# A change to a kernel

A Trainium2 kernel in raw Bass. Each change is traced through the code before it is run; then its result is given, and at the end why.

## The inputs

From the reference program:

~~~python
D_MODEL = 1024
BATCH = 1
SEQ = 512
DEPTH = 2
CHUNK = 64
Q_BLOCK = 128
HEAD_DIM = 64
HEADS_FOX = 6
HEADS_SB = 5
HEADS_DSA = 5
IDX_HEADS = 8
IDX_DIM = 64
DSA_TOPK_MAX = 256
D_FF = 4 * D_MODEL
PLE_DIM = 256
ROPE_THETA = 10000.0
LN_EPS = 1e-5
N_BRANCH = 3
NEG = -1e30
DEEPNORM_ALPHA = (2 * DEPTH) ** 0.25
DEEPNORM_BETA = (8 * DEPTH) ** -0.25
W_FOX = HEADS_FOX * HEAD_DIM
W_SB = HEADS_SB * HEAD_DIM
W_DSA = HEADS_DSA * HEAD_DIM
IN_SPLITS = (W_FOX, W_FOX, W_FOX, HEADS_FOX,
             W_SB, W_SB, W_SB,
             W_DSA, HEAD_DIM, HEAD_DIM,
             IDX_HEADS * IDX_DIM, IDX_DIM, IDX_HEADS,
             N_BRANCH * D_MODEL)
C_IN = sum(IN_SPLITS)
D_NSA = 512
D_LRU = 512
D_CONV = 512
D_MIX = D_NSA + D_LRU + D_CONV
N_HEADS = D_NSA // HEAD_DIM
N_KV = 2
N_REP = N_HEADS // N_KV
KV_W = N_KV * HEAD_DIM
L_CMP = 32
S_CMP = 16
CMP_HIDDEN = 256
L_SLC = 64
K_SEL = 16
WINDOW = 512
LRU_BLOCKS = 8
LRU_BLOCK_W = D_LRU // LRU_BLOCKS
LRU_CONV = 4
def setup_inputs(seed=0):
    out = dict(first_inputs(seed))
    for name, value in second_inputs(seed + 1).items():
        if name != "x":
            out[name + "_2"] = value
    return out
def setup_inputs(seed=0):
    import zlib
    import numpy as np
    out = dict(_drawn_inputs(seed))
    spreads = {}
    factors = {'b_forget': 2.748,
     'norm_g_2': 3.154,
     'b_gate_2': 22.011,
     'cmp_pos_2': 8.0,
     'lru_b_a_2': 25.983,
     'lru_b_i_2': 8.0,
     'conv_dw_b_2': 5.063,
     'conv_ln_g_2': 8.0,
     'conv_ln_b_2': 8.0,
     'final_g_2': 8.051,
     'lru_conv_b_2': 2.795}
    for name, (base, spread) in spreads.items():
        noise = np.random.default_rng([zlib.crc32(name.encode()), seed]).standard_normal(out[name].shape)
        drawn = base * np.exp(spread * noise) if base else spread * noise
        out[name] = __import__('jax').numpy.asarray(drawn.astype(out[name].dtype))
    for name, factor in factors.items():
        out[name] = (out[name] * factor).astype(out[name].dtype)
    return out
~~~

## The kernel

This version passes the check below. Parts that the changes do not touch are left out, as marked.

~~~python
from contextlib import ExitStack
import math
import numpy as np
import concourse.bass as bass
from concourse import mybir
F32 = mybir.dt.float32
F32R = mybir.dt.float32r
BF16 = mybir.dt.bfloat16
I32 = mybir.dt.int32
ALU = mybir.AluOpType
ACT = mybir.ActivationFunctionType
AX = mybir.AxisListType.X
P = 128
SEQ = 512
D = 1024
KT = D // P
QB = SEQ // P
HD = 64
SLOTS = 4
DEPTH = 2
NEG = -1e30
MARK = -3e38
ALPHA = (2 * DEPTH) ** 0.25
# ... lines 24 to 30 left out
A_UP = A_GATE + 3 * KT
A_OUT = A_UP + KT
A_PLE = A_OUT + KT
A_FFN = A_PLE + 2
A_PG = A_FFN + 64
A_UNITS = A_PG + KT
assert A_UNITS % SLOTS == 0
A_GROUPS = A_UNITS // SLOTS
# ... lines 39 to 52 left out
PA_G1, PA_B1, PA_G2, PA_B2, PA_BF, PA_N = 0, 8, 16, 24, 32, 33
# ... lines 54 to 59 left out
B_OUTL, B_OUTC, B_OUTN = 48, 52, 56
# ... lines 61 to 63 left out
CONV_K, LRU_K = 31, 4
UC_W, UP_W = CONV_K - 1 + SEQ, LRU_K - 1 + SEQ
# ... lines 66 to 68 left out
PB_G, PB_BG, PB_BA, PB_BI, PB_LAM, PB_LCW, PB_LCB = 0, 8, 9, 13, 17, 21, 37
# ... lines 70 to 74 left out
def plan(nc, ctx):
    S = Plan()
    S.nc = nc
    base = -(-nc.sbuf_base // 64) * 64
    def at(name, shape, dt, kb):
        return nc.alloc_sbuf_tensor_at(name, shape, dt, offset=base + int(kb * 1024))
    W = KT * P
    WK = 187.75
    S.raw = [at(f"w_raw{s}", [P, W], F32, 4 * s) for s in range(SLOTS)]
    S.wh = [at(f"w_hi{s}", [P, W], F32R, 16 + 4 * s) for s in range(SLOTS)]
    S.wl = [at(f"w_lo{s}", [P, W], F32R, 32 + 4 * s) for s in range(SLOTS)]
    S.xh = at("x_hi", [P, KT * SEQ], F32R, 48)
    S.xl = at("x_lo", [P, KT * SEQ], F32R, 64)
    S.gates = at("gates", [P, 3 * KT * SEQ], F32, 80)
    S.ml = at("merged_lo", [P, KT * SEQ], F32R, 80)
    S.plep = at("ple_proj", [P, KT * SEQ], F32, 80)
    S.qkv = at("proj", [P, A_NPROJ * SEQ], F32, 96)
    S.t = at("ln_in", [P, KT * SEQ], F32, 96)
    S.yacc = at("ffn_sum", [P, KT * SEQ], F32, 96)
    S.praw = at("p_raw", [P, 2 * SEQ], F32, 112)
    S.ph = at("p_hi", [P, 2 * SEQ], F32R, 116)
    S.pl = at("p_lo", [P, 2 * SEQ], F32R, 120)
    S.r = [at(f"idx_relu{e}", [P, SEQ], F32, 96 + 2 * e) for e in range(2)]
    S.sacc = at("idx_sum", [P, 9 * P], F32, 100)
    S.nz = [at(f"neg_abs{e}", [P, n], F32, kb) for e, n, kb in ((0, 3 * P, WK + 16.5), (1, SEQ, 128))]
    S.score = at("idx_score", [P, 9 * P], F32, 140)
# ... lines 101 to 106 stand in the diff
    S.cos = at("cos", [P, SEQ], F32, 178)
    S.sin = at("sin", [P, SEQ], F32, 180)
    S.con = at("constants", [P, C_N], F32, 182)
    S.ones = at("ones", [P, P], F32, 185.75)
    S.negones = at("neg_ones", [P, P], F32, 186.25)
    S.idb = at("ident_bf", [P, P], BF16, 186.75)
    S.causb = at("causal_bf", [P, P], BF16, 187)
    S.strictb = at("strict_bf", [P, P], BF16, 187.25)
    S.chunkb = at("chunk_bf", [P, P], BF16, 187.5)
    S.wk = [at(f"work{n}", [P, SEQ], F32, WK + 2 * n) for n in range(8)]
    S.sp = at("softplus_sum", [P, 11 * P], F32, WK + 6)
    S.stk_w = at("stick_weights", [P, 10 * P], F32, WK + 11.5)
    S.c = at("log_f_sum", [P, SEQ], F32, WK + 16)
# ... lines 120 to 123 left out
    S.prmA = small("params_a", DEPTH * PA_N)
    S.cur = small("params_cur", PA_N)
    S.nm = [small(f"neg_max{e}", 1) for e in range(4)]
    S.top = [small(f"top8_{b}", 8) for b in range(3)]
    S.tick = small("tick", 32)
    S.eps = small("ln_eps", 1)
    S.res = at("residual", [P, KT * SEQ], F32, 80)
    S.q = at("b_q", [P, 4 * SEQ], F32, 96)
    S.kv = {n: at(f"b_{n}", [P, SEQ], F32, 104 + 2 * i) for i, n in enumerate(("kc", "ks", "kw", "vc", "vs", "vw", "gl"))}
    S.vbd = at("cmp_values", [P, 2 * 4 * HD], F32, 110)
    S.vtok = {"s": at("b_vs_tok", [P, SEQ], F32, 174.75), "w": at("b_vw_tok", [P, SEQ], F32, 112)}
    S.gate = at("b_gate_tok", [P, QB * 3 * B_HEADS], F32, 116)
    S.cm = at("cmp_norm", [P, 2 * QB * B_HEADS], F32, 116.5)
    S.mnh, S.mnl = at("nsa_hi", [P, 4 * SEQ], F32R, 142), at("nsa_lo", [P, 4 * SEQ], F32R, 118)
    S.zl, S.zc, S.zn = (at(f"silu_z_{n}", [P, 4 * SEQ], F32, 118 + 8 * i) for i, n in enumerate(("lru", "conv", "nsa")))
    S.uc = at("glu_out", [P, 4 * UC_W], F32, 142)
    S.cpt = at("cmp_turned", [P, 2 * SEQ], F32, 150.5)
    S.cacc = at("conv_sum", [P, 4 * SEQ], F32, 150.5)
    S.up = at("lru_in", [P, 4 * UP_W], F32, 158.5)
    S.la = at("lru_log_a", [P, 4 * SEQ], F32, 158.5)
    S.xc = at("lru_conv", [P, 4 * SEQ], F32, 166.75)
    S.xch, S.xcl = at("lru_conv_hi", [P, 4 * SEQ], F32R, 142), at("lru_conv_lo", [P, 4 * SEQ], F32R, 158.5)
    S.hkh, S.hkl = (at(f"cmp_hid_k_{n}", [P, 2 * NB2], F32R, 176.75 + d) for n, d in (("hi", 0), ("lo", 0.5)))
    S.kcb = at("cmp_keys", [P, HD], F32, 177.75)
    S.blk = [at(f"cmp_blocks_{n}", [P, 16 * NB2], F32, WK + kb) for kb, n in ((4, "k"), (0, "v"))]
    S.blkl = [at(f"cmp_blocks_{n}_lo", [P, 16 * NB2], F32R, WK + kb) for kb, n in ((4, "k"), (0, "v"))]
    S.blkh = [at(f"cmp_blocks_{n}_hi", [P, 16 * NB2], F32R, kb) for kb, n in ((122, "k"), (118, "v"))]
    S.lri, S.lrt = at("lru_i", [P, 4 * SEQ], F32, 142), at("lru_tmp", [P, 4 * SEQ], F32, 166.75)
    S.lnsq = [S.kv["vc"], S.kv["vw"], S.kv["kc"], S.wk[1]]
    S.lnstd = S.kv["vw"]
    S.unh, S.unl = at("un_hi", [P, 4 * SEQ], F32R, WK + 8), at("un_lo", [P, 4 * SEQ], F32R, 150.5)
    S.hvh, S.hvl = at("cmp_hid_v_hi", [P, SEQ], F32R, WK + 2), at("cmp_hid_v_lo", [P, SEQ], F32R, 104)
    S.pos = at("positions", [P, SEQ], I32, 166.75)
    S.tab = [at(f"angle{n}", [P, SEQ], F32, 118 + 2 * n) for n in range(4)]
    S.prmB = at("params_b", [P, SEQ], F32, WK + 16)
    S.cmask = small("cmp_mask", QB * 32)
    S.curB = small("params_b_cur", PB_N)
    S.lam = [small(f"lam{n}", 4) for n in range(5)]
    S.rg2, S.rs2 = small("gate_inv", 2), small("row_sums", 4)
    S.eps2, S.halfpi, S.tiny = small("rms_eps", 1), small("half_pi", 1), small("tiny", 1)
    S.ps = [nc.alloc_psum_tensor(f"bank{n}", [P, SEQ], F32) for n in range(8)]
    S.X = S.ps[4:]
    S.cmx, S.csum = ([S.X[3][:, 256 + 32 * n + 16 * h:256 + 32 * n + 16 * h + 16] for h in range(2)] for n in range(2))
    def sem(name):
        return ctx.enter_context(nc.semaphore(name))
    def ring(name):
        return [sem(f"{name}{s}") for s in range(SLOTS)]
    S.raw_landed, S.hi_ready, S.lo_ready = ring("raw_landed"), ring("hi_ready"), ring("lo_ready")
    S.unit_done, S.bank_free = ring("unit_done"), ring("bank_free")
    S.sem = sem
    S.con_landed = sem("con_landed")
    S.x_landed = ring("x_landed")
    S.x_ready = sem("x_ready")
    S.scaled = sem("scaled")
    S.rot_ready = sem("rot_ready")
    S.rope_done = sem("rope_done")
    S.vt_ready = sem("vt_ready")
    S.vt_done = sem("vt_done")
    S.logf_in = sem("logf_in")
    S.logf_out = sem("logf_out")
    S.idx_ready = sem("idx_ready")
    S.relu_done = sem("relu_done")
    S.idx_acc = sem("idx_acc")
    S.mask_ready = sem("mask_ready")
    S.fox_staged = sem("fox_staged")
    S.fox_aug = sem("fox_aug")
    S.stk_z = sem("stk_z")
    S.stk_na = sem("stk_na")
    S.stk_ln = sem("stk_ln")
    S.stk_sp = sem("stk_sp")
# ... lines 194 to 196 left out
    S.stk_oev = sem("stk_oev")
    S.ot_ready = sem("ot_ready")
    S.ot_hi = sem("ot_hi")
# ... lines 200 to 206 stand in the diff
    S.ln_d = sem("ln_d")
    S.norm_sq = sem("norm_sq")
    S.norm_var = sem("norm_var")
    S.norm_std = sem("norm_std")
    S.norm_y = sem("norm_y")
    S.norm_hi = sem("norm_hi")
    S.ffn_act = sem("ffn_act")
# ... lines 214 to 220 stand in the diff
    S.tab_ready = sem("tab_ready")
    S.res_ready = sem("res_ready")
# ... lines 223 to 261 left out
    S.first_out, S.first_added = sem("first_out"), sem("first_added")
    S.mc_y = sem("mc_y")
    S.mc_hi = sem("mc_hi")
    S.mc_ready = sem("mc_ready")
# ... lines 266 to 281 left out
        self.o = sem(f"{stage}_out_ready")
        self.out = sem(f"{stage}_out_used")
# ... lines 284 to 296 stand in the diff
    for k in range(KT):
        pe.wait_ge(ready, n0 + k + 1)
        for u in us:
            s = u % SLOTS
            if k == 0:
                pe.wait_ge(S.lo_ready[s], g + 1)
                pe.wait_ge(S.bank_free[s], banks[s] if banks else g + 1)
                if free:
                    free(s)
            pe_tile(S, s, k, S.ps[s][:, :], rh, rl, k, k == 0, k == KT - 1)
            if k == KT - 1:
                S.last.then_inc(S.unit_done[s], 1)
def pe_group(S, pe, u0, g, rh, rl, ready, n0, banks=None, wide=2, free=None):
    pe_side_by_side(S, pe, range(u0, u0 + wide), g, rh, rl, ready, n0, banks, free)
    for u in range(u0 + wide, u0 + SLOTS):
        if free:
            free(u % SLOTS)
        pe_unit(S, pe, u, g, S.ps[u % SLOTS][:, :], rh, rl,
                bank=banks[u % SLOTS] if banks else None).then_inc(S.unit_done[u % SLOTS], 1)
def pe_tile(S, s, w, out, rh, rl, k, first, last, lo=0, hi=P):
    nc = S.nc
    wh, wl = (t[s][lo:hi, w * P:(w + 1) * P] for t in (S.wh, S.wl))
    xh, xl = (t[lo:hi, k * SEQ:(k + 1) * SEQ] if isinstance(k, int) else t[lo:hi, bass.ds(k * SEQ, SEQ)] for t in (rh, rl))
# ... lines 320 to 322 left out
def act_split(S, act, u, g):
    s = u % SLOTS
    act.wait_ge(S.raw_landed[s], 16 * (g + 2))
    S.nc.scalar.activation(S.wh[s][:, :], S.raw[s][:, :], ACT.Copy).then_inc(S.hi_ready[s], 1)
# ... lines 327 to 335 left out
def pool_program(S, pool):
# ... lines 337 to 342 left out
    for L in range(DEPTH):
        first = B_BD // SLOTS
# ... lines 345 to 352 left out
        last = B_OUTL // SLOTS
# ... lines 354 to 540 left out
def stk_pe(S, pe, n0, h0, heads, fill=None):
# ... lines 542 to 561 left out
    for m in range(N):
# ... lines 563 to 565 left out
        bank = stk_bank(S, m)
# ... lines 567 to 601 left out
def stk_dve(S, dve, n0, h0, outs, between=None):
# ... lines 603 to 628 left out
    for m in range(N):
# ... lines 630 to 632 left out
        if between:
            between(m)
# ... lines 635 to 637 left out
        if n == 0 and e > 0:
            output(e - 1)
# ... lines 640 to 686 stand in the diff
    nc = S.nc
    for j in range(KT):
        act.wait_ge(S.norm_y, n0 * KT + j + 1)
        for o in (seq(S.xh, j), S.wk[4 + j % 4][:, :]):
            m = nc.scalar.activation(o, seq(t, j), ACT.Identity, scale=S.cur[:, g + j:g + j + 1], bias=S.cur[:, b + j:b + j + 1])
# ... lines 692 to 730 stand in the diff
        dve.drain()
# ... lines 732 to 736 left out
def gate_fill(S, pe, L, i, first, tiles):
    for x in tiles:
        j, k = divmod(x, KT)
        u = A_GATE + first + j
        s = u % SLOTS
        if k == 0:
            pe.wait_ge(S.lo_ready[s], GA(L, u, i) + 1)
            pe.wait_ge(S.bank_free[(u - 2) % SLOTS], GA(L, u - 2, i) + 2)
        pe_tile(S, s, k, S.ps[u % 2][:, :], S.xh, S.xl, k, k == 0, k == KT - 1)
        if k == KT - 1:
            S.last.then_inc(S.unit_done[s], 1)
def gate_share(S, pe, L, fill, c, calls):
    first, units = fill
# ... lines 750 to 755 left out
def a_tensor(S, pe):
    nc = S.nc
    ident = S.con[:, C_ID:C_ID + P]
    for L in range(DEPTH):
        G = lambda u, i=0: L * A_GROUPS + u // SLOTS + i
# ... lines 761 to 823 left out
        for i in range(2):
            for jj in range(4):
                u = A_UP + jj
                s = u % SLOTS
                pe.wait_ge(S.lo_ready[s], G(u, i) + 1)
                pe.wait_ge(S.bank_free[s], G(u, i) + 1)
                pe.wait_ge(S.merge_x, L * KT + i * 4 + jj + 1)
                XS, XD = S.X[2 * (jj % 2)][:, :], S.X[2 * (jj % 2) + 1][:, :]
                for n, (k, out, first, last, lo, hi) in enumerate((
# ... lines 833 to 837 left out
                    pe_tile(S, s, k, out, S.rh, S.rl, k, first, last, lo, hi)
                if i == 0 and jj == 0:
                    pe.wait_ge(S.ot_done, L * KT + KT)
                for w, x, stop in ((S.wh, S.rh, False), (S.wh, S.rl, False), (S.wl, S.rh, True)):
# ... lines 842 to 850 stand in the diff
            else:
                pe.wait_ge(S.bank_free[(A_PLE + d) % SLOTS], G(A_PLE + d) + 2)
        pe.wait_ge(S.p_ready, L + 1)
        for u in (A_OUT + 6, A_OUT + 7):
            pe.wait_ge(S.bank_free[u % SLOTS], G(u) + 2)
        pe.wait_ge(S.bank_free[(A_PLE + 1) % SLOTS], G(A_PLE + 1) + 1)
        for u in (A_PLE, A_PLE + 1):
            s = u % SLOTS
            pe.wait_ge(S.lo_ready[s], G(u) + 1)
            if u == A_PLE:
                pe.wait_ge(S.bank_free[s], G(u) + 1)
            for o in range(4):
# ... lines 863 to 866 left out
                S.last.then_inc(S.ple_in if o < 3 else S.unit_done[s], 1)
        def ffn_in(q, i, wide=2):
            pe_group(S, pe, A_FFN, G(A_FFN, q * 4 + i), S.xh, S.xl, S.x_ready, L * 2 * KT + KT, wide=wide,
                     free=lambda s: ple_free(1, s))
        def ffn_out(q):
            with pe.Fori(0, 2) as i:
                pe_group(S, pe, A_FFN, G(A_FFN, q * 4 + i + 2), S.rh, S.rl, S.ffn_h, (L * 4 + q) * KT + 2)
# ... lines 874 to 876 left out
        with pe.Fori(1, 4) as q:
# ... lines 878 to 886 stand in the diff
        s = u % SLOTS
        act.wait_ge(S.unit_done[s], g + 1)
        nc.scalar.activation(out, S.ps[u % banks][:, :], func).then_inc(S.bank_free[s], 1)
        act_split(S, act, u, g)
# ... lines 891 to 893 left out
    for L in range(DEPTH):
        G = lambda u, i=0: L * A_GROUPS + u // SLOTS + i
        with act.Fori(0, 6) as i:
            for u in range(SLOTS):
                take(u, G(u, i), cols(S.qkv, i * SLOTS + u), ACT.Copy)
# ... lines 899 to 961 left out
        act.wait_ge(S.stk_oev, L * 5 + 6)
        for n, k in enumerate(OUT_ORDER):
            if k in DSA_TILE:
                act.wait_ge(S.dsa.out, L * 3 + DSA_TILE.index(k) + 1)
            nc.scalar.activation(seq(S.rh, k), otok(S, k), ACT.Copy).then_inc(S.ot_hi, 1)
        with act.Fori(0, 2) as i:
            for jj in range(4):
# ... lines 969 to 973 left out
                act.wait_ge(S.unit_done[u % SLOTS], G(u, i) + 1)
                act_split(S, act, u, G(u, i))
        act.wait_ge(S.merge_done, (L + 1) * KT)
        act.dma_start(S.praw[:, :], T["p"][L]).then_inc(S.p_landed, 16)
        def out_used(x):
            u = A_OUT + x
            act.wait_ge(S.unit_done[u % SLOTS], G(u) + 1)
# ... lines 981 to 992 stand in the diff
            s = (A_PLE + d) % SLOTS
            if o < 3:
                act.wait_ge(S.ple_in, L * 6 + 3 * d + o + 1)
            else:
                act.wait_ge(S.unit_done[s], G(A_PLE + d) + 1)
            nc.scalar.activation(cols(S.plep, 4 * d + o), S.ps[o][:, :], ACT.Copy).then_inc(S.ple_out if o < 3 else S.bank_free[s], 1)
            if o == 3:
                act_split(S, act, A_PLE + d, G(A_PLE + d))
# ... lines 1001 to 1003 left out
        ln_act(S, act, L * 2, S.t, PA_G1, PA_B1, lambda j: [ple_take(d, o) for d, o in ple_share.get(j, ())])
        def ffn(q):
            with act.Fori(0, 2) as i:
                for j in range(SLOTS):
                    u = A_FFN + j
                    s, g = u % SLOTS, G(u, q * 4 + i)
                    act.wait_ge(S.unit_done[s], g + 1)
                    act.wait_ge(S.ffn_h, (L * 4 + q) * KT + i * SLOTS + j + 1)
                    nc.scalar.activation(S.wk[j % 2][:, :], S.ps[s][:, :], ACT.Relu).then_inc(S.bank_free[s], 1)
                    act.drain()
                    nc.scalar.activation(cols(S.rh, i * SLOTS + j), S.wk[j % 2][:, :], ACT.Square).then_inc(S.ffn_act, 1)
                    act_split(S, act, u, g)
            with act.Fori(0, 2) as i:
                for u in range(A_FFN, A_FFN + SLOTS):
                    g = G(u, q * 4 + i + 2)
                    act.wait_ge(S.unit_done[u % SLOTS], g + 1)
                    act_split(S, act, u, g)
        if L == DEPTH - 1:
# ... lines 1022 to 1025 left out
        if L == DEPTH - 1:
            act.wait_ge(S.ang_ready, 1)
            nc.scalar.activation(S.sin[:, :], S.tab[2][:, :], ACT.Sin)
            nc.scalar.activation(S.cos[:, :], S.tab[3][:, :], ACT.Sin, scale=-1.0, bias=S.halfpi[:, :]).then_inc(S.tab_ready, 1)
        ffn(3)
        for x in range(KT):
# ... lines 1032 to 1053 stand in the diff
        sc = S.score[:, SC0[b]:SC0[b] + (b + 1) * P]
        if half == 0:
# ... lines 1056 to 1082 left out
def a_vector(S, dve):
    nc = S.nc
    for L in range(DEPTH):
        G = lambda u, i=0: L * A_GROUPS + u // SLOTS + i
# ... lines 1087 to 1167 left out
        with dve.Fori(0, 2) as i:
            for jj in range(4):
                u = A_UP + jj
                s = u % SLOTS
                dve.wait_ge(S.unit_done[s], G(u, i) + 1)
                dve.wait_ge(S.gate_tanh, L * KT + i * 4 + jj + 1)
                a, b, c = S.wk[3 * (jj % 2)][:, :], S.wk[1][:, :], S.wk[2][:, :]
                nc.vector.scalar_tensor_tensor(out=a, in0=cols(S.gates, i * 4 + jj), scalar=1.0, in1=S.ps[s][:, :],
                                               op0=ALU.add, op1=ALU.mult).then_inc(S.bank_free[s], 1)
# ... lines 1177 to 1179 left out
                m.then_inc(S.merge_x, 1)
# ... lines 1181 to 1185 left out
                mh, ml = cols(S.mh, i * 4 + jj), cols(S.ml, i * 4 + jj)
                nc.vector.tensor_scalar(mh, a, 0.5, None, ALU.mult)
                dve.drain()
                nc.vector.scalar_tensor_tensor(out=ml, in0=a, scalar=0.5, in1=mh.bitcast(F32), op0=ALU.mult,
                                               op1=ALU.subtract).then_inc(S.merge_done, 1)
        dve.wait_ge(S.p_landed, 16 * (L + 1))
# ... lines 1192 to 1209 stand in the diff
        dve.drain()
        nc.vector.scalar_tensor_tensor(out=S.yacc[:, :], in0=S.xl[:, :].bitcast(F32), scalar=ALPHA, in1=S.yacc[:, :],
                                       op0=ALU.mult, op1=ALU.add)
        def ffn(q):
            with dve.Fori(0, 2) as i:
                for j in range(SLOTS):
# ... lines 1216 to 1219 left out
                    nc.vector.tensor_tensor(cols(S.rl, i * SLOTS + j), h, cols(S.rh, i * SLOTS + j).bitcast(F32),
                                            ALU.subtract).then_inc(S.ffn_h, 1)
            with dve.Fori(0, 2) as i:
                for j in range(SLOTS):
                    u = A_FFN + j
                    s = u % SLOTS
                    dve.wait_ge(S.unit_done[s], G(u, q * 4 + i + 2) + 1)
                    y = cols(S.yacc, i * SLOTS + j)
                    nc.vector.tensor_tensor(y, y, S.ps[s][:, :], ALU.add).then_inc(S.bank_free[s], 1)
        with dve.Fori(0, 2) as q:
            ffn(q)
        if L == DEPTH - 1:
# ... lines 1232 to 1234 left out
        for x in range(KT):
            u = A_PG + x
            s = u % SLOTS
# ... lines 1238 to 1249 stand in the diff
def BF(L, u, i=0):
    s = u % SLOTS
    mine = [v for v in B_BANKED if v % SLOTS == s]
    return 1 + DEPTH * A_GROUPS + L * len(mine) + sum(v < u for v in mine) + i
def seq(t, j):
    return t[:, j * SEQ:(j + 1) * SEQ]
def norm(n):
# ... lines 1257 to 1288 stand in the diff
            dve.drain()
def partner(S, u):
    s = u % SLOTS
    return S.ps[s - 2] if u < B_OUTL else S.X[(0, 2, 3, 0)[s]]
def two_outputs_pe(S, pe, L, u, rh, rl, k0, ready=None, n0=0):
    s = u % SLOTS
    pe.wait_ge(S.lo_ready[s], GB(L, u) + 1)
    pe.wait_ge(S.bank_free[s], BF(L, u))
    if u < B_OUTL:
        pe.wait_ge(S.bank_free[s - 2], BF(L, B_OUTL + s - 2))
    if u == B_OUTN + 3:
        pe.wait_ge(S.bank_free[0], BF(L, B_OUTN) + 1)
    for o, bank in ((0, S.ps[s]), (1, partner(S, u))):
        for k in range(4):
            if ready:
                pe.wait_ge(ready, n0 + k + 1)
            pe_tile(S, s, 4 * o + k, bank[:, :], rh, rl, k0 + k, k == 0, k == 3)
    S.last.then_inc(S.unit_done[s], 1)
# ... lines 1307 to 1335 left out
def b_tensor(S, pe):
# ... lines 1337 to 1340 left out
    for L in range(DEPTH):
        def dense(u):
            pe_unit(S, pe, u, GB(L, u), S.ps[u % SLOTS][:, :], S.xh, S.xl,
                    bank=BF(L, u)).then_inc(S.unit_done[u % SLOTS], 1)
# ... lines 1345 to 1483 left out
        pairs_pe(S, pe, S.nsa, L * 64, L * 32, nsa_pairs(S), ident,
                 lambda n, x: out_fill(S, pe, L, n // 16, n % 16 * 2 + x), nsa_ready)
# ... lines 1486 to 1496 stand in the diff
        s = u % SLOTS
        act.wait_ge(S.unit_done[s], GB(L, u, i) + 1)
        nc.scalar.activation(out, S.ps[s][:, :], func, **kw).then_inc(S.bank_free[s], 1)
        act_split(S, act, u, GB(L, u, i))
    def used(L, u, i=0):
# ... lines 1502 to 1508 stand in the diff
        for j in range(SLOTS):
            c = j * UC_W + CONV_K - 1
# ... lines 1511 to 1517 left out
        take(L, B_G, 0, S.kv["gl"][:, :], ACT.Tanh, scale=0.5, bias=S.curB[:, PB_BG:PB_BG + 1])
# ... lines 1519 to 1527 left out
        def hidden(kv, bank):
            nc.scalar.activation(S.wk[0][0:NB2, kv * 256:(kv + 1) * 256], bank[0:NB2, 0:256], ACT.Silu).then_inc(S.hid_act, 1)
# ... lines 1530 to 1559 left out
        for t in range(4):
# ... lines 1561 to 1566 left out
            nc.scalar.activation(seq(S.lri, t), i[:, :], ACT.Tanh, scale=0.5,
                                 bias=S.curB[:, PB_BI + t:PB_BI + t + 1]).then_inc(S.lru_gate, 1)
# ... lines 1569 to 1613 left out
        def nsa_after(n):
            if n and n % 4 == 0:
                i, j = divmod(n // 4 - 1, 4)
                used(L, B_OUTL + j, i)
            if n > 8 and n % 8 == 3:
                mix_hi(n // 8 - 1)
            if n in (0, 2):
                used(L, B_PW2 + n // 2)
            if n in (1, 3):
                for t in range(n - 1, n + 1):
                    act.wait_ge(S.mc_y, L * 4 + t + 1)
                    nc.scalar.activation(seq(S.xh, 4 + t), seq(S.zc, t), ACT.Copy).then_inc(S.mc_hi, 1)
        pairs_act(S, act, S.nsa, L * 64, L * 32, nsa_pairs(S), nsa_after)
        used(L, B_OUTL + 3, 1)
# ... lines 1628 to 1637 stand in the diff
def b_softplus(S, dve, L):
    nc = S.nc
# ... lines 1640 to 1660 left out
def b_vector(S, dve):
# ... lines 1662 to 1664 left out
    for L in range(DEPTH):
# ... lines 1666 to 1731 left out
        for pair in ((0, 1), (2, 3)):
            for k in range(LRU_K):
                for t in pair:
                    src, w, bank = S.up[:, t * UP_W + k:t * UP_W + k + SEQ], col(PB_LCW + t * LRU_K + k), S.X[t % 2][:, :]
# ... lines 1736 to 1847 left out
        def mix_lo(k):
# ... lines 1849 to 1851 left out
            nc.vector.tensor_tensor(seq(S.mnl, k), seq(S.zn, k), seq(S.mnh, k).bitcast(F32), ALU.subtract).then_inc(S.mn_ready, 1)
# ... lines 1853 to 1864 left out
        for j in range(4):
            s = (B_OUTN + j) % SLOTS
            dve.wait_ge(S.unit_done[s], GB(L, B_OUTN + j) + 1)
            nc.vector.tensor_tensor(seq(S.res, 2 * j), seq(S.res, 2 * j), S.ps[s][:, :], ALU.add).then_inc(S.res_ready, 1)
# ... lines 1869 to 1874 stand in the diff
            op0=ALU.mult, op1=ALU.mult).then_inc(S.y_done, 1)
def prime(S, dve, sems):
    for n, sm in enumerate([sm for sm, times in sems for _ in range(times)]):
        S.nc.vector.memset(S.tick[:, n:n + 1], 0.0).then_inc(sm, 1)
def setup_sync(S, sp, T):
# ... lines 1880 to 1883 left out
    for dst, src in ((S.con, T["con"]), (S.cos, T["cos"]), (S.sin, T["sin"]), (S.prmA, T["prm_a"]), (S.cmask, T["cmask"])):
# ... lines 1885 to 1891 stand in the diff
    nc.vector.memset(S.eps2[:, :], RMS_EPS)
    nc.vector.memset(S.halfpi[:, :], math.pi / 2)
    nc.vector.memset(S.tiny[:, :], 1e-30)
    for k in range(KT):
        if k % 2 == 0:
            dve.wait_ge(S.x_landed[k // 2], 16)
        nc.vector.tensor_copy(seq(S.xh, k), seq(S.t, k))
        dve.drain()
        nc.vector.tensor_tensor(seq(S.xl, k), seq(S.t, k), seq(S.xh, k).bitcast(F32), ALU.subtract).then_inc(S.x_ready, 1)
# ... lines 1901 to 1903 left out
def program(nc, T, out):
    with ExitStack() as ctx:
# ... lines 1906 to 1909 left out
        def _(sp):
            setup_sync(S, sp, T)
            sp_stream(S, sp, T["w"], groups)
            for j in range(KT):
                sp.wait_ge(S.y_done, j + 1)
                sp.dma_start(out[:, j * SEQ:(j + 1) * SEQ], seq(S.res, j)).then_inc(S.out_done, 16)
# ... lines 1916 to 2060 left out
~~~

## The check

Each version is built for the chip and then run in the instruction-level simulator with its race detector on. The run must end, and the outputs must be finite and agree with the reference within bounds. A version can fail by a data race, a semaphore race, a deadlock, NaN or inf, wrong values, a read of memory that it has not written, or a refusal by the build. The simulator fills memory that was never written with NaN and refuses most reads of bytes that still belong to an earlier tile.

## Change 1, to the kernel above

~~~diff
--- before.py
+++ after.py
@@ -101,6 +101,7 @@
     S.dmask = at("sparse_mask", [P, 9 * P], BF16, 144.5)
     S.rh = at("rhs_hi", [P, KT * SEQ], F32R, 130)
     S.rl = at("rhs_lo", [P, KT * SEQ], F32R, 146)
+    S.lnoff = at("ln_rest_sum", [P, SEQ], F32, 146)
     S.vt = at("v_tok", [P, QB * A_NVT * P], F32, 148)
     S.otok = at("o_tok", [P, QB * D], F32, 162)
     S.mh = at("merged_hi", [P, KT * SEQ], F32R, 162)
@@ -200,7 +201,9 @@
     S.ot_done = sem("ot_done")
     S.merge_x = sem("merge_x")
     S.merge_done = sem("merge_done")
-    S.t_ready = sem("t_ready")
+    S.ln_sum = sem("ln_sum")
+    S.ln_rest = sem("ln_rest")
+    S.sq_added = sem("sq_added")
     S.ln_mean = sem("ln_mean")
     S.ln_off, S.ln_offsq, S.ln_v = sem("ln_off"), sem("ln_offsq"), sem("ln_v")
     S.ple_in, S.ple_out = sem("ple_in"), sem("ple_out")
@@ -214,7 +217,7 @@
     S.ffn_h = sem("ffn_h")
     S.p_landed = sem("p_landed")
     S.p_ready = sem("p_ready")
-    S.y_ready = sem("y_ready")
+    S.tanh_used = sem("tanh_used")
     S.out_done = sem("out_done")
     S.pb_landed = sem("pb_landed")
     S.ang_ready = sem("ang_ready")
@@ -284,13 +287,15 @@
 def cols(t, j, n=SEQ, w=None):
     w = n if w is None else w
     return t[:, j * n:j * n + w] if isinstance(j, int) else t[:, bass.ds(j * n, w)]
-def pe_unit(S, pe, u, g, out, rh, rl, ready=None, n0=0, bank=None):
+def pe_unit(S, pe, u, g, out, rh, rl, ready=None, n0=0, bank=None, middle=None):
     s = u % SLOTS
     pe.wait_ge(S.lo_ready[s], g + 1)
     pe.wait_ge(S.bank_free[s], g + 1 if bank is None else bank)
     for k in range(KT):
         if ready:
             pe.wait_ge(ready, n0 + k + 1)
+        if middle and k == KT // 2:
+            middle()
         pe_tile(S, s, k, out, rh, rl, k, k == 0, k == KT - 1)
     return S.last
 def pe_side_by_side(S, pe, us, g, rh, rl, ready, n0, banks=None, free=None):
@@ -640,47 +645,51 @@
     output(len(outs) - 1)
 def stk_v(S, col, i):
     return lambda kt: cols2(S.vt, kt * A_NVT * P + col, i, 2 * HD, HD)
-def ln_units_pe(S, pe, n0, t_sem, t0, t, unit):
-    def first_mean(j):
-        pe.wait_ge(t_sem, t0 + j + 1)
-        return S.nc.tensor.matmul(S.X[0][:, :], S.ones[:, :], seq(t, j), start=(j == 0), stop=(j == 3))
+def ln_units_pe(S, pe, n0, t, unit):
+    def first_mean():
+        pe.wait_ge(S.ln_sum, n0 + 1)
+        S.nc.tensor.matmul(S.X[0][:, :], S.ones[:, :], S.wk[0][:, :], start=True, stop=True).then_inc(S.ln_mean, 1)
     for x in range(KT):
-        unit(x)
-        if 1 <= x <= 4:
-            m = first_mean(x - 1)
-            if x == 4:
-                m.then_inc(S.ln_mean, 1)
-        if x == 6:
-            for j in range(4):
-                ln_square_pe(S, pe, n0, j)
-            for j in (4, 5):
-                ln_offset_pe(S, pe, n0, t, j)
-    for j in (4, 5, 6):
-        ln_square_pe(S, pe, n0, j)
-    for j in (6, 7):
-        ln_offset_pe(S, pe, n0, t, j)
-    ln_square_pe(S, pe, n0, 7)
-def ln_square_pe(S, pe, n0, j):
-    pe.wait_ge(S.norm_sq, n0 * KT + j + 1)
-    S.nc.tensor.matmul(S.X[1][:, :], S.ones[:, :], S.wk[j % 4][:, :], start=(j == 0),
-                       stop=(j == KT - 1)).then_inc(S.norm_var, 1)
-def ln_offset_pe(S, pe, n0, t, j):
-    pe.wait_ge(S.ln_d, n0 * KT + j + 1)
-    m = S.nc.tensor.matmul(S.X[2][:, :], S.ones[:, :], seq(t, j), start=(j == 4), stop=(j == KT - 1))
-    if j == KT - 1:
-        m.then_inc(S.ln_off, 1)
+        unit(x, first_mean if x == 4 else None)
+    pe.wait_ge(S.ln_rest, n0 + 1)
+    S.nc.tensor.matmul(S.X[2][:, :], S.ones[:, :], S.lnoff[:, :], start=True, stop=False)
+    squares_pe(S, pe, n0, 6, True)
+    pe.wait_ge(S.ln_d, n0 * KT + KT)
+    S.nc.tensor.matmul(S.X[2][:, :], S.ones[:, :], seq(t, KT - 1), start=False, stop=True).then_inc(S.ln_off, 1)
+    square_pe(S, pe, n0, 7, True)
+def added(n):
+    return 6 * min(n, 2 * DEPTH) + 5 * max(n - 2 * DEPTH - 1, 0)
+def var_count(n):
+    return n + (KT - 1) * (n > 2 * DEPTH)
+def squares_pe(S, pe, n, count, first):
+    pe.wait_ge(S.sq_added, added(n) + count)
+    S.nc.tensor.matmul(S.X[1][:, :], S.ones[:, :], S.wk[0][:, :], start=first, stop=False)
+def square_buffer(S, j):
+    return S.wk[j % 4 if j < 4 else 1 + (j - 4) % 3]
+def square_pe(S, pe, n, j, last):
+    pe.wait_ge(S.norm_sq, n * KT + j + 1)
+    m = S.nc.tensor.matmul(S.X[1][:, :], S.ones[:, :], square_buffer(S, j)[:, :], start=False, stop=last)
+    if last:
+        m.then_inc(S.norm_var, 1)
+def square_wait(S, act, n, j):
+    if j >= 4:
+        act.wait_ge(S.sq_added, added(n) + j - 3)
+def add_square(S, dve, n, j):
+    dve.wait_ge(S.norm_sq, n * KT + j + 1)
+    S.nc.vector.tensor_tensor(S.wk[0][:, :], S.wk[0][:, :], square_buffer(S, j)[:, :], ALU.add).then_inc(S.sq_added, 1)
+    dve.drain()
 def ln_square_act(S, act, n0, t, j):
     act.wait_ge(S.ln_d, n0 * KT + j + 1)
-    if j >= 4:
-        act.wait_ge(S.norm_var, n0 * KT + j - 3)
-    S.nc.scalar.activation(S.wk[j % 4][:, :], seq(t, j), ACT.Square).then_inc(S.norm_sq, 1)
+    square_wait(S, act, n0, j)
+    S.nc.scalar.activation(square_buffer(S, j)[:, :], seq(t, j), ACT.Square).then_inc(S.norm_sq, 1)
+LN_SQUARES = {4: (0, 1, 2, 3), 5: (4, 5), 6: (6,)}
 def ln_root_act(S, act, n0, t):
     S.nc.scalar.preload_act_table_set("natural_log_exp_and_others")
     ln_square_act(S, act, n0, t, 7)
     act.wait_ge(S.ln_off, n0 + 1)
-    S.nc.scalar.activation(S.wk[0][:, :], S.X[2][:, :], ACT.Square).then_inc(S.ln_offsq, 1)
+    S.nc.scalar.activation(S.wk[2][:, :], S.X[2][:, :], ACT.Square).then_inc(S.ln_offsq, 1)
     act.wait_ge(S.ln_v, n0 + 1)
-    S.nc.scalar.activation(S.wk[2][:, :], S.wk[1][:, :], ACT.Ln, bias=S.eps[:, :])
+    S.nc.scalar.activation(S.wk[2][:, :], S.wk[3][:, :], ACT.Ln, bias=S.eps[:, :])
     act.drain()
     S.nc.scalar.activation(S.X[3][:, :], S.wk[2][:, :], ACT.Exp, scale=-0.5).then_inc(S.norm_std, 1)
 def ln_act(S, act, n0, t, g, b, between=None):
@@ -692,39 +701,61 @@
         m.then_inc(S.norm_hi, 1)
         if between:
             between(j)
-def ln_last_act(S, act, n0, t, g, b):
+def ln_last_act(S, act, n0, t, g, b, between):
     for j in range(KT):
         act.wait_ge(S.norm_y, n0 * KT + j + 1)
         if j >= 4:
-            act.wait_ge(S.norm_var, norm(0) * KT + j - 3)
+            act.wait_ge(S.norm_var, var_count(norm(0)) + j - 3)
         scale, bias = S.cur[:, g + j:g + j + 1], S.cur[:, b + j:b + j + 1]
         S.nc.scalar.activation(S.wk[4 + j % 4][:, :], seq(t, j), ACT.Square, scale=scale, bias=bias).then_inc(S.norm_sq, 1)
         S.nc.scalar.activation(seq(S.res, j), seq(t, j), ACT.Identity, scale=scale, bias=bias)
-def ln_less_first_dve(S, dve, n0, t, x):
+        between(j)
+def ln_less_first_dve(S, dve, n0, t, j):
+    if j == 0:
+        dve.wait_ge(S.ln_mean, n0 + 1)
+    S.nc.vector.scalar_tensor_tensor(out=seq(t, j), in0=S.X[0][:, :], scalar=-2.0, in1=seq(t, j), op0=ALU.mult,
+                                     op1=ALU.add).then_inc(S.ln_d, 1)
+def ln_sums_dve(S, dve, n0, t, x):
+    add = lambda out, a, b: S.nc.vector.tensor_tensor(out, a, b, ALU.add)
+    s, off = S.wk[0][:, :], S.lnoff[:, :]
+    if 1 <= x <= 3:
+        m = add(s, seq(t, 0) if x == 1 else s, seq(t, x))
+        if x == 3:
+            m.then_inc(S.ln_sum, 1)
+            for j in range(4):
+                ln_less_first_dve(S, dve, n0, t, j)
     if x == 4:
-        dve.wait_ge(S.ln_mean, n0 + 1)
-    for j in range(0 if x == 4 else x, x + 1):
-        if x >= 4:
-            S.nc.vector.scalar_tensor_tensor(out=seq(t, j), in0=S.X[0][:, :], scalar=-2.0, in1=seq(t, j), op0=ALU.mult,
-                                             op1=ALU.add).then_inc(S.ln_d, 1)
+        ln_less_first_dve(S, dve, n0, t, x)
+    if x in (5, 6):
+        m = add(off, seq(t, 4) if x == 5 else off, seq(t, x))
+        if x == 6:
+            m.then_inc(S.ln_rest, 1)
+    dve.drain()
+def ln_squares_dve(S, dve, n0, x):
+    for j in {4: (1, 2, 3), 5: (4,), 6: (5, 6)}.get(x, ()):
+        add_square(S, dve, n0, j)
 def ln_dve(S, dve, n0, t, last=False):
     nc = S.nc
     tiles = [seq(t, j) for j in range(KT)]
-    dve.wait_ge(S.ln_offsq, n0 + 1)
-    dve.wait_ge(S.norm_var, n0 * KT + KT)
-    nc.vector.tensor_tensor(S.wk[1][:, :], S.X[1][:, :], S.wk[0][:, :], ALU.subtract).then_inc(S.ln_v, 1)
+    AHEAD = 3
     def center(j):
         nc.vector.tensor_tensor(tiles[j], tiles[j], S.X[2][:, :], ALU.subtract)
+    dve.wait_ge(S.ln_off, n0 + 1)
     center(0)
+    dve.wait_ge(S.ln_offsq, n0 + 1)
+    dve.wait_ge(S.norm_var, var_count(n0 + 1))
+    nc.vector.tensor_tensor(S.wk[3][:, :], S.X[1][:, :], S.wk[2][:, :], ALU.subtract).then_inc(S.ln_v, 1)
+    for j in range(1, AHEAD):
+        center(j)
     dve.wait_ge(S.norm_std, n0 + 1)
     dve.drain()
-    for j in range(KT + 2):
+    for j in range(KT + 1):
         if j < KT:
             nc.vector.tensor_tensor(tiles[j], tiles[j], S.X[3][:, :], ALU.mult).then_inc(S.norm_y, 1)
-        if j + 1 < KT:
-            center(j + 1)
-        if j >= 2 and not last:
-            q = j - 2
+        if AHEAD <= j + AHEAD - 1 < KT and j >= 1:
+            center(j + AHEAD - 1)
+        if j >= 1 and not last:
+            q = j - 1
             dve.wait_ge(S.norm_hi, n0 * KT + q + 1)
             nc.vector.tensor_tensor(seq(S.xl, q), S.wk[4 + q % 4][:, :], seq(S.xh, q).bitcast(F32),
                                     ALU.subtract).then_inc(S.x_ready, 1)
@@ -842,9 +873,10 @@
                     for e, out in enumerate((XS, XD)):
                         m = nc.tensor.matmul(out, w[s][half(e), 5 * P:6 * P], x[half(e), 5 * SEQ:6 * SEQ], start=False, stop=stop)
                 m.then_inc(S.unit_done[s], 1)
-        ln_units_pe(S, pe, L * 2, S.t_ready, L * KT, S.t,
-                    lambda x: pe_unit(S, pe, A_OUT + x, G(A_OUT + x), S.ps[(A_OUT + x) % SLOTS][:, :], S.mh, S.ml,
-                                      None if x else S.merge_done, L * KT).then_inc(S.unit_done[(A_OUT + x) % SLOTS], 1))
+        ln_units_pe(S, pe, L * 2, S.t,
+                    lambda x, middle: pe_unit(S, pe, A_OUT + x, G(A_OUT + x), S.ps[(A_OUT + x) % SLOTS][:, :], S.mh, S.ml,
+                                              None if x else S.merge_done, L * KT,
+                                              middle=middle).then_inc(S.unit_done[(A_OUT + x) % SLOTS], 1))
         def ple_free(d, o):
             if o < 3:
                 pe.wait_ge(S.ple_out, L * 6 + 3 * d + o + 1)
@@ -878,9 +910,9 @@
             with pe.Fori(0, 2) as i:
                 ffn_in(q, i)
             ffn_out(q)
-        ln_units_pe(S, pe, L * 2 + 1, S.y_ready, L * KT + 2, S.yacc,
-                    lambda x: pe_unit(S, pe, A_PG + x, G(A_PG + x), S.ps[(A_PG + x) % SLOTS][:, :], S.xh,
-                                      S.xl).then_inc(S.unit_done[(A_PG + x) % SLOTS], 1))
+        ln_units_pe(S, pe, L * 2 + 1, S.yacc,
+                    lambda x, middle: pe_unit(S, pe, A_PG + x, G(A_PG + x), S.ps[(A_PG + x) % SLOTS][:, :], S.xh, S.xl,
+                                              middle=middle).then_inc(S.unit_done[(A_PG + x) % SLOTS], 1))
 def a_scalar(S, act, T):
     nc = S.nc
     def take(u, g, out, func, banks=SLOTS):
@@ -981,12 +1013,8 @@
             act_split(S, act, u, G(u))
         for x in range(7):
             out_used(x)
-            if x == 5:
-                for j in range(4):
-                    ln_square_act(S, act, L * 2, S.t, j)
-            if x == 6:
-                for j in range(4, 7):
-                    ln_square_act(S, act, L * 2, S.t, j)
+            for j in LN_SQUARES.get(x, ()):
+                ln_square_act(S, act, L * 2, S.t, j)
         ln_root_act(S, act, L * 2, S.t)
         out_used(7)
         def ple_take(d, o):
@@ -1032,22 +1060,18 @@
             u = A_PG + x
             s, g = u % SLOTS, G(u)
             act.wait_ge(S.unit_done[s], g + 1)
-            act.wait_ge(S.y_ready, L * KT + x + 1)
+            act.wait_ge(S.tanh_used, L * KT + x + 1)
             nc.scalar.activation(S.wk[4 + x % 2][:, :], S.ps[s][:, :], ACT.Tanh, scale=0.5).then_inc(S.bank_free[s], 1)
             if x < KT - 1:
                 act_split(S, act, u, g)
-            if x == 5:
-                for j in range(4):
-                    ln_square_act(S, act, L * 2 + 1, S.yacc, j)
-            if x == 6:
-                for j in range(4, 7):
-                    ln_square_act(S, act, L * 2 + 1, S.yacc, j)
+            for j in LN_SQUARES.get(x, ()):
+                ln_square_act(S, act, L * 2 + 1, S.yacc, j)
         ln_root_act(S, act, L * 2 + 1, S.yacc)
-        act_split(S, act, A_PG + 7, G(A_PG + 7))
+        last_split = lambda j: j == 2 and act_split(S, act, A_PG + 7, G(A_PG + 7))
         if L < DEPTH - 1:
-            ln_act(S, act, L * 2 + 1, S.yacc, PA_G2, PA_B2)
+            ln_act(S, act, L * 2 + 1, S.yacc, PA_G2, PA_B2, last_split)
         else:
-            ln_last_act(S, act, L * 2 + 1, S.yacc, PA_G2, PA_B2)
+            ln_last_act(S, act, L * 2 + 1, S.yacc, PA_G2, PA_B2, last_split)
 def top_round(S, dve, half):
     nc = S.nc
     for b in range(1, QB):
@@ -1192,18 +1216,33 @@
         nc.vector.tensor_copy(S.ph[:, :], S.praw[:, :])
         dve.drain()
         nc.vector.tensor_tensor(S.pl[:, :], S.praw[:, :], S.ph[:, :].bitcast(F32), ALU.subtract).then_inc(S.p_ready, 1)
+        def shifted(x):
+            h = S.wk[4 + x % 2][:, :]
+            nc.vector.scalar_tensor_tensor(out=h, in0=S.X[0][:, :], scalar=-2.0 / ALPHA, in1=seq(S.xl, x).bitcast(F32),
+                                           op0=ALU.mult, op1=ALU.add)
+            dve.drain()
+            nc.vector.tensor_tensor(h, h, seq(S.xh, x).bitcast(F32), ALU.add)
         for x in range(KT):
             u = A_OUT + x
             s = u % SLOTS
             dve.wait_ge(S.unit_done[s], G(u) + 1)
             t = seq(S.t, x)
-            nc.vector.scalar_tensor_tensor(out=t, in0=seq(S.xh, x).bitcast(F32), scalar=ALPHA,
-                                           in1=S.ps[s][:, :], op0=ALU.mult, op1=ALU.add).then_inc(S.bank_free[s], 1)
-            dve.drain()
-            nc.vector.scalar_tensor_tensor(out=t, in0=seq(S.xl, x).bitcast(F32), scalar=ALPHA,
-                                           in1=t, op0=ALU.mult, op1=ALU.add).then_inc(S.t_ready, 1)
-            dve.drain()
-            ln_less_first_dve(S, dve, L * 2, S.t, x)
+            if x <= 4:
+                nc.vector.scalar_tensor_tensor(out=t, in0=seq(S.xh, x).bitcast(F32), scalar=ALPHA,
+                                               in1=S.ps[s][:, :], op0=ALU.mult, op1=ALU.add).then_inc(S.bank_free[s], 1)
+                dve.drain()
+                nc.vector.scalar_tensor_tensor(out=t, in0=seq(S.xl, x).bitcast(F32), scalar=ALPHA,
+                                               in1=t, op0=ALU.mult, op1=ALU.add)
+                dve.drain()
+            else:
+                nc.vector.scalar_tensor_tensor(out=t, in0=S.wk[4 + x % 2][:, :], scalar=ALPHA, in1=S.ps[s][:, :],
+                                               op0=ALU.mult, op1=ALU.add).then_inc(S.ln_d, 1)
+                dve.drain()
+                free_bank(S, dve, u)
+            ln_sums_dve(S, dve, L * 2, S.t, x)
+            if 4 <= x < KT - 1:
+                shifted(x + 1)
+            ln_squares_dve(S, dve, L * 2, x)
         ln_dve(S, dve, L * 2, S.t)
         dve.drain()
         nc.vector.tensor_scalar(S.yacc[:, :], S.xh[:, :].bitcast(F32), ALPHA, None, ALU.mult)
@@ -1238,12 +1277,17 @@
             dve.wait_ge(S.bank_free[s], G(u) + 2)
             a, y = S.wk[6 + x % 2][:, :], seq(S.yacc, x)
             nc.vector.scalar_tensor_tensor(out=a, in0=S.wk[4 + x % 2][:, :], scalar=1.0, in1=seq(S.plep, x),
-                                           op0=ALU.add, op1=ALU.mult)
+                                           op0=ALU.add, op1=ALU.mult).then_inc(S.tanh_used, 1)
             dve.drain()
-            nc.vector.scalar_tensor_tensor(out=y, in0=a, scalar=0.5, in1=y, op0=ALU.mult,
-                                           op1=ALU.add).then_inc(S.y_ready, 1)
+            m = nc.vector.scalar_tensor_tensor(out=y, in0=a, scalar=0.5, in1=y, op0=ALU.mult, op1=ALU.add)
+            if x > 4:
+                m.then_inc(S.ln_d, 1)
             dve.drain()
-            ln_less_first_dve(S, dve, L * 2 + 1, S.yacc, x)
+            ln_sums_dve(S, dve, L * 2 + 1, S.yacc, x)
+            if 4 <= x < KT - 1:
+                nxt = seq(S.yacc, x + 1)
+                nc.vector.scalar_tensor_tensor(out=nxt, in0=S.X[0][:, :], scalar=-2.0, in1=nxt, op0=ALU.mult, op1=ALU.add)
+            ln_squares_dve(S, dve, L * 2 + 1, x)
         ln_dve(S, dve, L * 2 + 1, S.yacc, L == DEPTH - 1)
 def GB(L, u, i=0):
     return DEPTH * A_GROUPS + L * B_GROUPS + u // SLOTS + i
@@ -1257,32 +1301,32 @@
     return 2 * DEPTH + n
 def rms_pe(S, pe, n0, j):
     pe.wait_ge(S.norm_sq, norm(n0) * KT + j + 1)
-    S.nc.tensor.matmul(S.X[1][:, :], S.ones[:, :], S.wk[j % 4 + (0 if n0 else 4)][:, :], start=(j == 0),
+    S.nc.tensor.matmul(S.X[1][:, :], S.ones[:, :], S.wk[4 + j % 4][:, :], start=(j == 0),
                        stop=(j == KT - 1)).then_inc(S.norm_var, 1)
 def rms_square(S, act, n0, j):
     act.wait_ge(S.res_ready, (n0 - 1) * KT + j + 1)
-    if j >= 4:
-        act.wait_ge(S.norm_var, norm(n0) * KT + j - 3)
-    S.nc.scalar.activation(S.wk[j % 4][:, :], seq(S.res, j), ACT.Square).then_inc(S.norm_sq, 1)
+    square_wait(S, act, norm(n0), j)
+    S.nc.scalar.activation(square_buffer(S, j)[:, :], seq(S.res, j), ACT.Square).then_inc(S.norm_sq, 1)
 def rms_root(S, act, n0):
-    act.wait_ge(S.norm_var, norm(n0) * KT + KT)
+    act.wait_ge(S.norm_var, var_count(norm(n0) + 1))
     S.nc.scalar.activation(S.wk[2][:, :], S.X[1][:, :], ACT.Ln, bias=S.eps2[:, :])
     act.drain()
     S.nc.scalar.activation(S.X[2][:, :], S.wk[2][:, :], ACT.Exp, scale=-0.5).then_inc(S.norm_std, 1)
-def rms_act(S, act, n0):
+def rms_act(S, act, n0, between):
     rms_root(S, act, n0)
     for j in range(KT):
         act.wait_ge(S.norm_y, norm(n0) * KT + j + 1)
         S.nc.scalar.activation(seq(S.xh, j), S.wk[4 + j % 4][:, :], ACT.Copy).then_inc(S.norm_hi, 1)
+        between(j)
 def rms_dve(S, dve, n0):
     nc = S.nc
     dve.wait_ge(S.norm_std, norm(n0) + 1)
-    for j in range(KT + 2):
+    for j in range(KT + 1):
         if j < KT:
             nc.vector.scalar_tensor_tensor(out=S.wk[4 + j % 4][:, :], in0=seq(S.res, j), scalar=S.curB[:, PB_G + j:PB_G + j + 1],
                                            in1=S.X[2][:, :], op0=ALU.mult, op1=ALU.mult).then_inc(S.norm_y, 1)
-        if j >= 2:
-            q = j - 2
+        if j >= 1:
+            q = j - 1
             dve.wait_ge(S.norm_hi, (norm(n0) - 1) * KT + q + 1)
             nc.vector.tensor_tensor(seq(S.xl, q), S.wk[4 + q % 4][:, :], seq(S.xh, q).bitcast(F32),
                                     ALU.subtract).then_inc(S.x_ready, 1)
@@ -1486,11 +1530,9 @@
         pe.wait_ge(S.first_added, L * 8 + 9)
         for j in range(4):
             two_outputs_pe(S, pe, L, B_OUTN + j, S.mnh, S.mnl, 0, None if j else S.mn_ready, L * 4)
-            for x in range(2 * j - 2, 2 * j):
-                if x >= 0:
-                    rms_pe(S, pe, L + 1, x)
-        rms_pe(S, pe, L + 1, KT - 2)
-        rms_pe(S, pe, L + 1, KT - 1)
+        squares_pe(S, pe, norm(L + 1), 5, True)
+        square_pe(S, pe, norm(L + 1), 6, False)
+        square_pe(S, pe, norm(L + 1), 7, True)
 def b_scalar(S, act, T):
     nc = S.nc
     def take(L, u, i, out, func, **kw):
@@ -1502,7 +1544,7 @@
         act.wait_ge(S.unit_done[u % SLOTS], GB(L, u, i) + 1)
         act_split(S, act, u, GB(L, u, i))
     for L in range(DEPTH):
-        rms_act(S, act, L)
+        rms_act(S, act, L, lambda j: j == 2 and L and used(L - 1, B_OUTN + 3))
         act.wait_ge(S.x_ready, KT * (1 + 2 * DEPTH) + L * KT)
         act.wait_ge(S.lam_in, L + 1)
         nc.scalar.activation(S.lam[0][:, :], S.lam[0][:, :], ACT.Exp).then_inc(S.lam_out, 1)
@@ -1628,10 +1670,12 @@
         mix_hi(3)
         nc.scalar.preload_act_table_set("natural_log_exp_and_others")
         for j in range(4):
-            used(L, B_OUTN + j)
+            if j < 3:
+                used(L, B_OUTN + j)
             for x in (2 * j, 2 * j + 1):
                 rms_square(S, act, L + 1, x)
     rms_root(S, act, DEPTH)
+    used(DEPTH - 1, B_OUTN + 3)
 def free_bank(S, dve, u):
     s = u % SLOTS
     S.nc.vector.memset(S.tick[:, 24 + s:25 + s], 0.0).then_inc(S.bank_free[s], 1)
@@ -1869,6 +1913,8 @@
             nc.vector.tensor_tensor(seq(S.res, 2 * j + 1), seq(S.res, 2 * j + 1), partner(S, B_OUTN + j)[:, :],
                                     ALU.add).then_inc(S.res_ready, 1)
             free_bank(S, dve, B_OUTN + j)
+            for x in ((1,), (2, 3), (4, 5), ())[j]:
+                add_square(S, dve, norm(L + 1), x)
     dve.wait_ge(S.norm_std, norm(DEPTH) + 1)
     for j in range(KT):
         stt(out=seq(S.res, j), in0=seq(S.res, j), scalar=S.prmB[:, PB_FINAL + j:PB_FINAL + j + 1], in1=S.X[2][:, :],
@@ -1885,7 +1931,7 @@
         sp.dma_start(dst[:, :], src).then_inc(S.con_landed, 16)
 def setup_vector(S, dve):
     nc = S.nc
-    prime(S, dve, [(b, 1) for b in S.bank_free] + [(S.stk_oev, 1), (S.first_added, 1), (S.mc_ready, 1), (S.merge_x, 2), (S.ffn_h, 2), (S.y_ready, 2)])
+    prime(S, dve, [(b, 1) for b in S.bank_free] + [(S.stk_oev, 1), (S.first_added, 1), (S.mc_ready, 1), (S.merge_x, 2), (S.ffn_h, 2), (S.tanh_used, 2)])
     nc.vector.memset(S.ones[:, :], 1.0 / D)
     nc.vector.memset(S.negones[:, :], -1.0)
     nc.vector.memset(S.eps[:, :], LN_EPS)
~~~

### Trace

1. Hunks in order.
- Adds `S.lnoff` at 146 to 148 KiB, over tile 0 of `S.rl`.
- `t_ready` gives way to `ln_sum`, `ln_rest`, `sq_added`; `y_ready` to `tanh_used`.
- `pe_unit` gains a `middle` hook at k=4.
- `ln_units_pe` is rewritten: one mean matmul from `wk[0]` into X[0], X[2] from `lnoff` and tile 7, X[1] from `wk[0]` and the last square. New counters `added`, `var_count`; `ln_root_act` now uses `wk[2]`, `wk[3]`.
- `ln_last_act` uses `var_count` and `between`; new `ln_sums_dve`, `ln_squares_dve`; `ln_dve` moves `center(0)` earlier, AHEAD=3, low-part lag 1.
- Two callers in `a_tensor`; `LN_SQUARES` in two ScalarE loops; `tanh_used` wait; deferred split.
- VectorE: `shifted` in `wk[4]`, `wk[5]`; second norm pre-shifts `yacc`.
- RMS norm: `wk` indices, counters, lag, `squares_pe`, deferred `used`, `add_square`, priming.

2. Does `sq_added` count up? Each layer norm adds tiles 1,2,3 / 4 / 5,6, six increments, so n=0..3 start at 0, 6, 12, 18. Norm 4 adds none: `added(4)`=24, `added(5)`=24, `added(6)`=29, with five adds (1 / 2,3 / 4,5) per later norm. `squares_pe` waits for 6 at n=0, 29 at n=5, 34 at n=6. All are reached exactly.

3. Does `norm_var`? Layer norms give one each, `var_count(n0+1)`=n0+1 up to 4. Norm 4 gives eight through `rms_pe`: `ln_last_act` waits 4+j-3, and `rms_root` waits `var_count(5)`=12. Then 13 and 14, matching `var_count(6)` and `var_count(7)`. `ln_d` gets four at x=3, one at x=4, one each at x=5,6,7: eight per norm. `tanh_used` is primed 2 and rises once per x, so the Tanh at x waits for the read at x-2 of the same `wk[4 + x % 2]`.

4. Is a square buffer overwritten early? Buffers for j=0..7 are `wk` 0,1,2,3,1,2,3,1. Square 4 waits one add (tile 1), square 5 two, square 6 three, square 7 four (tile 4, in `wk[1]`). Each frees the right buffer. Square 0 overwrites the sum in `wk[0]`; it waits `ln_d`, which follows `ln_mean`, attached to the matmul that read `wk[0]`. In the RMS path with five adds, TensorE reads `wk[0]`, `wk[3]` (6) and `wk[1]` (7), each behind `sq_added` or `norm_sq`, and the `Ln` into `wk[2]` waits `norm_var`, which follows all adds.

5. `wk[2]` for the offset square: it held square 5. `ln_off` comes from the last X[2] matmul, issued after `squares_pe` waited for six adds, so the read of square 5 is complete. The `Ln` into `wk[2]` waits `ln_v`, whose subtract read it; `wk[3]` held square 6, added and drained earlier on VectorE.

6. Deadlock in the first norm? TensorE in unit 4 at k=4 waits `ln_sum`, which VectorE gives at x=3 after `unit_done` of unit 3. VectorE then waits `ln_mean`, given at once. At x=4 VectorE waits squares 1..3, which ScalarE issues after `out_used(4)`; at x=6 it waits square 6, needing `ln_d` 7, already given at x=6. `bank_free` for units 5..7 comes from x=1..3. In the second norm, VectorE at x=5 waits Tanh 5, which follows squares 0..3, and square 4 after Tanh 5 needs add 1 from x=4. No cycle forms. The deferred splits still run once per unit, at j=2 of the next norm, and that norm needs no weight unit first; `sp_stream` and the low split are left out.

7. Values. `ones` is 1/1024, and four tiles hold 512 features, so X[0] is half their mean and the factor -2 is kept. `shifted` builds xl + xh - (2/ALPHA)·X[0]; times ALPHA plus the bank gives the shifted tile. `lnoff` sums tiles 4,5,6, all shifted by then, and tile 7 joins in the second matmul. X[2] and X[1] are different banks, so the interleaved groups keep their own start flags. Centering covers tile 0, tiles 1,2, then j+2 for j=1..5, tiles 3..7, each two trips before its multiply. `lnoff` is written at x=5 before any read; TensorE read `rl` before `unit_done` of the up units. TensorE writes X[0] again only after this norm's VectorE reads, through `ln_sum`.

8. Same-engine neighbours on VectorE. `shifted(x+1)` and the `nxt` update end without a drain, but `ln_squares_dve` at x=4,5,6 ends in `add_square` with `dve.drain()`. At x=3 the write of tiles by `ln_less_first_dve` follows reads of them by the add; the wait on `ln_mean` sits between, after `ln_sum`. With lag 1 in `rms_dve`, trip 4 overwrites `wk[4]` after its read at trip 1, which a drain ends.

9. The moved `center(0)`. Before, it followed `wait_ge(S.ln_offsq...)` and `wait_ge(S.norm_var...)`. Now `dve.wait_ge(S.ln_off, n0 + 1)` is directly followed by `center(0)`, with two questions.
(a) Tile 0 is written; did ScalarE finish reading it? `add_square` waited `norm_sq` past square 0, so that closes.
(b) `center(0)` reads `S.X[2][:, :]` on VectorE. In `ln_root_act`, `act.wait_ge(S.ln_off, n0 + 1)` is directly followed by `activation(S.wk[2][:, :], S.X[2][:, :], ACT.Square)`. Both engines are released by the same increment and read the whole bank, all 128 partitions. The wait on `ln_offsq`, which marks the end of the ScalarE read, comes only after `center(0)`. Nothing orders the two.

10. Is read against read harmless here? The Trainium skill, "PSUM — Partial Sum Buffer", states that any two of TensorE, ScalarE and VectorE on one bank and quadrant at once raise a collision error, a ScalarE read with a VectorE read included, and that colliding reads mostly return wrong data. This kernel is raw Bass, so no tracker serializes them. ScalarE may be delayed by the table load and square 7, yet that is timing, not an order. The pair occurs first at n0=0 and in each of the four layer norms.

11. Other banks. X[0] has TensorE then VectorE alone. X[1] is read by the subtract after `norm_var`; the last square matmul into X[1] may overlap `center(0)`, but on another bank. Centers 1,2 follow `ln_offsq`, and ScalarE's `Exp` writes X[3], read after `norm_std`. In the RMS path X[1] is no `partner` bank, which are X[0], X[2], X[3]. Two more semaphores net one extra beyond two removed and replaced; the full count is left out.

12. Weighing. Counts, buffer reuse and values all close on printed lines, and so does progress but for the left-out lines named in step 6. One fault stands on every schedule as a missing order: the ScalarE Square and the VectorE `center(0)` on bank X[2], both behind `ln_off` only, where the earlier version held VectorE behind `ln_offsq`. The doubt is whether the detector reports two reads; the Trainium skill does not say. The forecast is a PSUM bank conflict in the first layer norm.

Verdict before the run: it fails with a data race (chance of passing: 38 in 100).

### Result

The version failed with a data race.

~~~text
PsumBankConflict: PSUM bank conflict (core 0): Activation READ(bank6) and the earlier DVE READ(bank6) both use PSUM bank 6, partitions 0-31, and nothing orders them: the earlier instruction is DVE instruction #521 and engine Activation is only synchronized with DVE instructions through #519.
Prior Instruction I-14982 : DVE TensorTensor wait:S[ln_off]>=1 out=[dt.float32@ln_in_67_set:[[4096, 128], [1, 512]]] in=[dt.float32@ln_in_67_set:[[4096, 128], [1, 512]], dt.float32@bank6_set:[[512, 128], [1, 512]]] op=AluOpType.subtract 
Current Instruction I-10899 : ACT Activation wait:S[ln_off]>=1 out=[dt.float32@work2_96_set:[[512, 128], [1, 512]]] in=[dt.float32@bank6_set:[[512, 128], [1, 512]], 0, 1, 0] func=ActivationFunctionType.Square  update:S[ln_offsq]++1
~~~

## Trying a fix

Step 9 found this fault: bank 6 is `S.X[2]`; DVE #521, I-14982, is `center(0)`, and ACT I-10899 is the offset Square. `S.ln_off` alone releases both. The repair tried here puts `center(0)` behind `S.ln_offsq`, without holding it for `S.norm_var`.

~~~diff
--- before.py
+++ after.py
@@ -741,7 +741,6 @@
     def center(j):
         nc.vector.tensor_tensor(tiles[j], tiles[j], S.X[2][:, :], ALU.subtract)
-    dve.wait_ge(S.ln_off, n0 + 1)
+    dve.wait_ge(S.ln_offsq, n0 + 1)
     center(0)
-    dve.wait_ge(S.ln_offsq, n0 + 1)
     dve.wait_ge(S.norm_var, var_count(n0 + 1))
     nc.vector.tensor_tensor(S.wk[3][:, :], S.X[1][:, :], S.wk[2][:, :], ALU.subtract).then_inc(S.ln_v, 1)
~~~

The completed ScalarE Square raises `S.ln_offsq`, so every VectorE read of `S.X[2]` now follows it, in all four layer norms. The Square does not depend on `center(0)`, so no cycle arises, and no count changes. `center(0)` still precedes the `S.norm_var` wait, as the change intended. The remaining risk is a fault in left-out lines or in the new RMS path that this stop concealed. Chance of passing: 77 in 100.

The patched version passed the check.

The pass confirms that moving `center(0)` behind `S.ln_offsq` clears the conflict and that no second fault stopped the simulator; the patched version was not run on a chip. It is a cure, and the rest of the change stays. What it gives up is the possible overlap of the offset Square with `center(0)`. Reading `S.X[2]` in the other order, the Square behind a new VectorE increment, would also order the pair.

## Why change 1 failed

The Trainium skill, "PSUM — Partial Sum Buffer", gives the rule: two engines on one bank and 32-partition quadrant at once collide, reads against reads included. Before the change, `dve.wait_ge(S.ln_offsq, n0 + 1)` stood above `center(0)` and kept the two reads apart.

A chip is exposed too (not run): by that page, if the reads overlap, the run ends with a collision error and the readers mostly get wrong data.

The trace in hindsight. Steps 9 and 10 decided it, and they hold. One count is false: step 11, "Two more semaphores net one extra beyond two removed"; four are added (`ln_sum`, `ln_rest`, `sq_added`, `tanh_used`) and two removed (`t_ready`, `y_ready`), a net of two. The doubt in step 12, whether the detector reports two reads, is settled: it does. Step 6 rested on left-out lines (`sp_stream`, the low split) for the deferred splits; the patched version keeps them, which clears them in the simulator only. The same step places them all "at j=2 of the next norm", which is false for the last one: `used(DEPTH - 1, B_OUTN + 3)` stands after `rms_root(S, act, DEPTH)`. The drain in `rms_dve` that step 8 relies on is printed, as the `dve.drain()` just above `partner`. Step 7 says that TensorE writes X[0] again only "through `ln_sum`". That holds for the next mean matmul, but not for every writer: in the next layer the up units write `XS`, which is `S.X[0]` for even `jj`, before that layer's `ln_sum`, so other waits must order them. The patched version keeps this code, and the check reported nothing there. No second fault was named, and the patched version showed none.

To carry over. When a raw Bass change moves a PSUM access ahead of a wait, list every access by another engine to the same bank and 32-partition quadrants, and check that a chain of semaphores orders each such pair. Two readers on different engines that only the same producer increment releases are unordered with each other and can collide.
